# Paired seven-product projection, deferred q/k scaling and gate work, and a second down projection with more chunks in seven-product form

A Trainium2 kernel in Tile, reviewed for correctness before it was run.

## The reference

~~~python
import math
import jax, jax.numpy as jnp
from jax import lax
import numpy as np
D_MODEL = 2048
BATCH = 1
SEQ = 256
DEPTH = 1
HEAD_DIM = 128
H_A = 4
H_B = 6
H_C = 6
N_HEADS = H_A + H_B + H_C
H_SOFT = H_B + H_C
MIX_WIDTH = N_HEADS * HEAD_DIM
N_BRANCH = 3
D_FF = -(-(8 * D_MODEL) // (3 * 256)) * 256
Q_BLOCK = 128
MOBA_BLOCK = 256
MOBA_TOPK = 3
MOBA_Q_CHUNK = 32
DILATIONS = ((128, 1), (512, 4), (2048, 16))
BAND_BLOCK = 128
N_BUCKETS = 32
MAX_DISTANCE = 2048
RMS_EPS = 1e-6
NEG_INF = -1e30
kernel_name = 'hybrid_sb_moba_dilated_block'
def rmsnorm(x, g):
    xf = x.astype(jnp.float32)
    y = xf * lax.rsqrt(jnp.mean(xf * xf, axis=-1, keepdims=True) + RMS_EPS)
    return (y * g.astype(jnp.float32)).astype(x.dtype)
def t5_bucket(dist):
    max_exact = N_BUCKETS // 2
    d = jnp.maximum(dist, 0)
    df = jnp.maximum(d, 1).astype(jnp.float32)
    large = max_exact + (jnp.log(df / max_exact) / math.log(MAX_DISTANCE / max_exact)
                         * (N_BUCKETS - max_exact)).astype(jnp.int32)
    large = jnp.minimum(large, N_BUCKETS - 1)
    return jnp.where(d < max_exact, d, large)
def stick_breaking_attention(q, k, v):
    B, H, S, hd = q.shape
    scale = hd ** -0.5
    kpos = jnp.arange(S)
    def block(i):
        t0 = i * Q_BLOCK
        qb = lax.dynamic_slice_in_dim(q, t0, Q_BLOCK, axis=2)
        z = jnp.einsum('bhqd,bhkd->bhqk', qb, k).astype(jnp.float32) * scale
        qpos = t0 + jnp.arange(Q_BLOCK)
        past = kpos[None, :] < qpos[:, None]
        log_beta = jax.nn.log_sigmoid(z)
        log_1mb = jnp.where(past, jax.nn.log_sigmoid(-z), 0.0)
        after = lax.cumsum(log_1mb, axis=3, reverse=True) - log_1mb
        w = jnp.where(past, jnp.exp(log_beta + after), 0.0)
        return jnp.einsum('bhqk,bhkd->bhqd', w.astype(v.dtype), v)
    out = lax.map(block, jnp.arange(S // Q_BLOCK))
    return jnp.moveaxis(out, 0, 2).reshape(B, H, S, hd)
def moba_attention(q, k, v, bias_table):
    B, H, S, hd = q.shape
    nb = -(-S // MOBA_BLOCK)
    s_pad = nb * MOBA_BLOCK
    pad = ((0, 0), (0, 0), (0, s_pad - S), (0, 0))
    kp, vp = jnp.pad(k, pad), jnp.pad(v, pad)
    kblk = kp.reshape(B, H, nb, MOBA_BLOCK, hd)
    vblk = vp.reshape(B, H, nb, MOBA_BLOCK, hd)
    scale = hd ** -0.5
    bias_hb = bias_table.T.astype(jnp.float32)
    n_sel = min(MOBA_TOPK, nb - 1)
    own_blk = jnp.arange(S) // MOBA_BLOCK
    if n_sel > 0:
        kmean = jnp.mean(kblk, axis=3)
        gate = jnp.einsum('bhsd,bhnd->bhsn', q, kmean).astype(jnp.float32)
        fully_past = jnp.arange(nb)[None, :] < own_blk[:, None]
        gate = jnp.where(fully_past, gate, NEG_INF)
        _, sel = lax.top_k(gate, n_sel)
        sel_ok = sel < own_blk[:, None]
    b_idx = jnp.arange(B)[:, None, None, None]
    h_idx = jnp.arange(H)[None, :, None, None]
    in_blk = jnp.arange(MOBA_BLOCK)
    def chunk(i):
        t0 = i * MOBA_Q_CHUNK
        qc = lax.dynamic_slice_in_dim(q, t0, MOBA_Q_CHUNK, axis=2)
        tq = t0 + jnp.arange(MOBA_Q_CHUNK)
        b0 = (t0 // MOBA_BLOCK) * MOBA_BLOCK
        k_own = lax.dynamic_slice_in_dim(kp, b0, MOBA_BLOCK, axis=2)
        v_own = lax.dynamic_slice_in_dim(vp, b0, MOBA_BLOCK, axis=2)
        dist = tq[:, None] - (b0 + in_blk)[None, :]
        l_own = jnp.einsum('bhqd,bhkd->bhqk', qc, k_own).astype(jnp.float32) * scale
        l_own = jnp.where(dist >= 0, l_own + bias_hb[:, t5_bucket(dist)], NEG_INF)
        if n_sel == 0:
            p = jax.nn.softmax(l_own, axis=-1).astype(v.dtype)
            return jnp.einsum('bhqk,bhkd->bhqd', p, v_own)
        sc = lax.dynamic_slice_in_dim(sel, t0, MOBA_Q_CHUNK, axis=2)
        ok = lax.dynamic_slice_in_dim(sel_ok, t0, MOBA_Q_CHUNK, axis=2)
        k_sel = kblk[b_idx, h_idx, sc]
        v_sel = vblk[b_idx, h_idx, sc]
        dist_sel = tq[:, None, None] - (sc[..., None] * MOBA_BLOCK + in_blk)
        l_sel = jnp.einsum('bhqd,bhqnkd->bhqnk', qc, k_sel).astype(jnp.float32) * scale
        l_sel = l_sel + bias_hb[h_idx[..., None], t5_bucket(dist_sel)]
        n_past = n_sel * MOBA_BLOCK
        l_sel = jnp.where(ok[..., None], l_sel, NEG_INF).reshape(B, H, MOBA_Q_CHUNK, n_past)
        p = jax.nn.softmax(jnp.concatenate([l_sel, l_own], axis=-1), axis=-1).astype(v.dtype)
        o = jnp.einsum('bhqk,bhqkd->bhqd', p[..., :n_past],
                       v_sel.reshape(B, H, MOBA_Q_CHUNK, n_past, hd))
        return o + jnp.einsum('bhqk,bhkd->bhqd', p[..., n_past:], v_own)
    out = lax.map(chunk, jnp.arange(S // MOBA_Q_CHUNK))
    return jnp.moveaxis(out, 0, 2).reshape(B, H, S, hd)
def dilated_attention(q, k, v, bias_table):
    B, H, S, hd = q.shape
    scale = hd ** -0.5
    bb = BAND_BLOCK
    qi = jnp.arange(bb)[:, None]
    kj = jnp.arange(2 * bb)[None, :]
    delta = qi + bb - kj
    outs, lses = [], []
    for window, r in DILATIONS:
        span = window // r
        L = S // r
        nb = -(-L // bb)
        Lp = nb * bb
        def to_sub(t):
            t = t.reshape(B, H, L, r, hd).swapaxes(2, 3)
            return jnp.pad(t, ((0, 0), (0, 0), (0, 0), (0, Lp - L), (0, 0)))
        def band(t):
            t = jnp.pad(to_sub(t), ((0, 0), (0, 0), (0, 0), (bb, 0), (0, 0))).reshape(B, H, r, nb + 1, bb, hd)
            return jnp.concatenate([t[:, :, :, :-1], t[:, :, :, 1:]], axis=4)
        qs = to_sub(q).reshape(B, H, r, nb, bb, hd)
        kb, vb = band(k), band(v)
        key_idx = (jnp.arange(nb)[:, None, None] - 1) * bb + kj[None]
        mask = (delta >= 0) & (delta <= span) & (key_idx >= 0)
        bias = jnp.transpose(bias_table[t5_bucket(delta * r)], (2, 0, 1)).astype(jnp.float32)
        logits = jnp.einsum('bhrnqd,bhrnkd->bhrnqk', qs, kb).astype(jnp.float32) * scale
        logits = jnp.where(mask, logits + bias[:, None, None], NEG_INF)
        m = jnp.max(logits, axis=-1, keepdims=True)
        p = jnp.exp(logits - m)
        den = jnp.sum(p, axis=-1, keepdims=True)
        o = jnp.einsum('bhrnqk,bhrnkd->bhrnqd', (p / den).astype(v.dtype), vb)
        lse = (m + jnp.log(den))[..., 0]
        def from_sub(t):
            t = t.reshape((B, H, r, Lp) + t.shape[5:])[:, :, :, :L]
            return jnp.swapaxes(t, 2, 3).reshape((B, H, S) + t.shape[4:])
        outs.append(from_sub(o))
        lses.append(from_sub(lse))
    w = jax.nn.softmax(jnp.stack(lses, axis=0), axis=0)
    return jnp.einsum('gbhs,gbhsd->bhsd', w.astype(v.dtype), jnp.stack(outs, axis=0))
def hybrid_layer(x, g_mix, w_in, q_gain, k_gain, w_branch, w_out, g_ffn, w_gu, w_down, rel_bias):
    B, S, _ = x.shape
    h = rmsnorm(x, g_mix)
    proj = h @ w_in
    qkv = proj[..., :3 * MIX_WIDTH].reshape(B, S, 3, N_HEADS, HEAD_DIM)
    qkv = jnp.transpose(qkv, (2, 0, 3, 1, 4))
    q, k, v = qkv[0], qkv[1], qkv[2]
    gates = jax.nn.sigmoid(proj[..., 3 * MIX_WIDTH:].astype(jnp.float32)).astype(x.dtype)
    gates = gates.reshape(B, S, N_BRANCH, D_MODEL)
    o_a = stick_breaking_attention(q[:, :H_A], k[:, :H_A], v[:, :H_A])
    qn = rmsnorm(q[:, H_A:], q_gain[:, None, :])
    kn = rmsnorm(k[:, H_A:], k_gain[:, None, :])
    o_b = moba_attention(qn[:, :H_B], kn[:, :H_B], v[:, H_A:H_A + H_B], rel_bias[:, :H_B])
    o_c = dilated_attention(qn[:, H_B:], kn[:, H_B:], v[:, H_A + H_B:], rel_bias[:, H_B:])
    def flat(o):
        return jnp.transpose(o, (0, 2, 1, 3)).reshape(B, S, -1)
    ea, eb = H_A * HEAD_DIM, (H_A + H_B) * HEAD_DIM
    merged = (gates[:, :, 0] * (flat(o_a) @ w_branch[:ea])
              + gates[:, :, 1] * (flat(o_b) @ w_branch[ea:eb])
              + gates[:, :, 2] * (flat(o_c) @ w_branch[eb:]))
    x = x + merged @ w_out
    h2 = rmsnorm(x, g_ffn)
    gu = h2 @ w_gu
    x = x + (jax.nn.silu(gu[..., :D_FF]) * gu[..., D_FF:]) @ w_down
    return x
def setup_inputs(seed: int = 0) -> dict:
    key = jax.random.key(seed)
    ks = jax.random.split(key, 11)
    def nrm(k, shape, s):
        return jax.random.normal(k, shape, jnp.float32) * s
    return {
        'x': nrm(ks[0], (BATCH, SEQ, D_MODEL), 1.0),
        'g_mix': 1.0 + nrm(ks[1], (DEPTH, D_MODEL), 0.02),
        'w_in': nrm(ks[2], (DEPTH, D_MODEL, 3 * MIX_WIDTH + N_BRANCH * D_MODEL), D_MODEL ** -0.5),
        'q_gain': 1.0 + nrm(ks[3], (DEPTH, H_SOFT, HEAD_DIM), 0.02),
        'k_gain': 1.0 + nrm(ks[4], (DEPTH, H_SOFT, HEAD_DIM), 0.02),
        'w_branch': nrm(ks[5], (DEPTH, MIX_WIDTH, D_MODEL), (MIX_WIDTH / N_BRANCH) ** -0.5),
        'w_out': nrm(ks[6], (DEPTH, D_MODEL, D_MODEL), D_MODEL ** -0.5),
        'g_ffn': 1.0 + nrm(ks[7], (DEPTH, D_MODEL), 0.02),
        'w_gu': nrm(ks[8], (DEPTH, D_MODEL, 2 * D_FF), D_MODEL ** -0.5),
        'w_down': nrm(ks[9], (DEPTH, D_FF, D_MODEL), D_FF ** -0.5),
        'rel_bias': nrm(ks[10], (N_BUCKETS, H_SOFT), 0.5),
    }
def reference(x, g_mix, w_in, q_gain, k_gain, w_branch, w_out, g_ffn, w_gu, w_down, rel_bias):
    for l in range(DEPTH):
        x = hybrid_layer(x, g_mix[l], w_in[l], q_gain[l], k_gain[l], w_branch[l], w_out[l],
                         g_ffn[l], w_gu[l], w_down[l], rel_bias)
    return x
_drawn_inputs = setup_inputs
def setup_inputs(seed=0):
    import zlib
    import numpy as np
    out = dict(_drawn_inputs(seed))
    spreads = {}
    factors = {'g_mix': 5.4, 'q_gain': 8.0, 'k_gain': 8.0, 'g_ffn': 4.011}
    for name, (base, spread) in spreads.items():
        noise = np.random.default_rng([zlib.crc32(name.encode()), seed]).standard_normal(out[name].shape)
        drawn = base * np.exp(spread * noise) if base else spread * noise
        out[name] = __import__('jax').numpy.asarray(drawn.astype(out[name].dtype))
    for name, factor in factors.items():
        out[name] = (out[name] * factor).astype(out[name].dtype)
    return out
~~~

## The kernel before

This version passed the check below.

Parts that the change does not touch are left out, as marked.

~~~python
from contextlib import ExitStack
import numpy as np
import concourse.bass as bass
import concourse.tile as tile
from concourse import mybir
from concourse._compat import with_exitstack
F32 = mybir.dt.float32
F32R = mybir.dt.float32r
U16 = mybir.dt.uint16
AF = mybir.ActivationFunctionType
ALU = mybir.AluOpType
AX = mybir.AxisListType
PSUM = bass.MemoryType.PSUM
DRAM = bass.MemoryType.DRAM
P = 128
D = 2048
S = 256
NT = S // P
KT = D // P
HD = 128
H_A, H_B, H_C = 4, 6, 6
NH = H_A + H_B + H_C
H_SOFT = H_B + H_C
D_FF = 5632
NF = D_FF // P
NB = 512
EPS = 1e-6
SCALE = HD ** -0.5
N_BUCKETS = 32
MAX_DISTANCE = 2048
NEG = -1e30
NDIST = 3 * P - 1
def distance_tables():
# ... lines 34 to 44 left out
    extra = np.concatenate([np.tile(causal, (H_B, 1)), np.tile(dilated, (H_C, 1))])
    return onehot, extra.astype(np.float32)
@with_exitstack
def hybrid_block(ctx: ExitStack, tc: tile.TileContext, x, w_in, w_branch, w_out, w_gu, w_down, rel_bias,
# ... lines 49 to 51 left out
    consts = ctx.enter_context(tc.tile_pool(name="consts", bufs=1))
    small = ctx.enter_context(tc.tile_pool(name="small", bufs=2))
    acc = ctx.enter_context(tc.tile_pool(name="acc", bufs=2, space=PSUM))
    tr = ctx.enter_context(tc.tile_pool(name="tr", bufs=2, space=PSUM))
    pat = ExitStack()
    att = pat.enter_context(tc.tile_pool(name="att", bufs=1, space=PSUM))
    dram = ctx.enter_context(tc.tile_pool(name="dram", bufs=1, space=DRAM))
    consts.tile([P, 276], F32, name="fill")
    fac = consts.tile([P, P], F32, name="fac")
# ... lines 61 to 63 left out
    ident = consts.tile([P, P], F32, name="ident")
# ... lines 65 to 67 left out
    def pool(stack, name, side, bufs=1):
        return stack.enter_context(tc.tile_pool(name=name, bufs=bufs, side=side, reuse_waits="tile"))
    h2_stack, ph1, pm, pgx = ExitStack(), ExitStack(), ExitStack(), ExitStack()
    LINE = 512
    pool(ctx, "rim", "right").tile([P, (LINE - 32) // 4], F32, name="rim")
# ... lines 73 to 75 left out
    def half_kb(dt=F32):
        return scratch.tile([P, NB], dt, name="sc")
    turn = ["ps", "qs"]
    def banks():
        turn.reverse()
        return [acc.tile([P, NB], F32, name=turn[1]) for _ in range(2)]
    def fetch(dst, src):
        tc.keep_in_program_order(nc.sync.dma_start(dst, src))
    def split(hi, lo, src, pin=False):
        for op in nc.scalar.copy(hi, src), nc.vector.tensor_sub(lo, src, hi.bitcast(F32)):
            if pin:
# ... lines 87 to 89 left out
    def raw_weights(w, row0, c, col0):
        raw = wpool.tile([P, 2, NB], F32, name="w_raw", bufs=4)
        return raw, nc.sync.dma_start(raw, block(w, row0 // P + c, col0))
    def weights(w, row0, k0, nk, col0, there=()):
        for i, c in enumerate(range(k0, nk, 2)):
            raw = there[i] if i < len(there) else raw_weights(w, row0, c, col0)[0]
            hi = wpool.tile([P, 2, NB], F32R, name="w_hi")
            lo = wpool.tile([P, 2, NB], F32R, name="w_lo")
# ... lines 98 to 101 left out
    def advance(queue):
        while queue:
# ... lines 104 to 106 left out
            except StopIteration:
                queue.pop(0)
    def finish_stages(queue):
        while queue:
            advance(queue)
    def project(acts, k0, w, row0, nk, col0, ps=None, done=0, there=(), last=1):
        ps = ps or banks()
        held = []
# ... lines 115 to 134 left out
    def rsqrt_mean(dst, ss, n, cols):
        v = small.tile([P, cols], F32, name=f"rs_v{cols}")
        nc.vector.tensor_scalar(v, ss, 1.0 / n, EPS, op0=ALU.mult, op1=ALU.add)
        y = small.tile([P, cols], F32, name=f"rs_y{cols}")
        nc.scalar.activation(y, v, AF.Ln)
        nc.scalar.activation(y, y, AF.Exp, scale=-0.5)
        t = small.tile([P, cols], F32, name=f"rs_t{cols}")
# ... lines 142 to 146 left out
    def transpose4(src):
        pt = tr.tile([P, 4, P], F32, name="tr")
# ... lines 149 to 151 left out
    class Columns:
        def __init__(self, pl, name, nk):
            self.hi, self.lo = (pl.tile([P, nk, S], F32R, name=f"{name}_{n}") for n in ("hi", "lo"))
        def put(self, c, t, src):
            k, q = slice(4 * c, 4 * c + 4), slice(t * P, (t + 1) * P)
            split(self.hi[:, k, q], self.lo[:, k, q], src)
        def plain(self, t, k):
            return self.hi[:, k, t * P:(t + 1) * P], self.lo[:, k, t * P:(t + 1) * P]
    def sums(t0, t1, pin=False):
        a11, a12, a21, a22 = (a[:, 2 * kh:2 * kh + 2, :] for a in (t0, t1) for kh in range(2))
        first = nc.vector.tensor_sub(a22, a21, a22)
# ... lines 163 to 167 left out
    SUM_AT = {3: (1, 0), 5: (1, 1), 6: (0, 0), 7: (0, 1)}
    class Sums:
# ... lines 170 to 174 left out
        def place(self, pl, c):
            self.s[c] = [pl.tile([P, 4, S], F32R, name=f"{self.name}_s{n}{c}") for n in ("hi", "lo")]
        def put_sums(self, c, t0, t1, whole=None):
            sums(t0, t1)
            if whole is not None:
                split(*self.s[c], whole)
            else:
                for t, a in enumerate((t0, t1)):
                    split(*[x[:, :, t * P:(t + 1) * P] for x in self.s[c]], a)
        def form(self, f, c, j):
            if f in SUM_AT:
                kh, t = SUM_AT[f]
                return [x[:, 2 * kh + j, t * P:(t + 1) * P] for x in self.s[c]]
            return self.plain(*{1: (0, 4 * c + j), 2: (0, 4 * c + 2 + j), 4: (1, 4 * c + 2 + j)}[f])
    class Chunks(Sums):
# ... lines 190 to 195 left out
        def place(self, pl, c):
            if c in self.wc:
                super().place(pl, c)
                self.t[c] = [[pl.tile(sh, F32R, name=f"{self.name}_{t}{n}{c}") for n in ("hi", "lo")]
                             for t, sh in enumerate(([P, 4, P], [P, 2, P]))]
            else:
                self.t[c] = [pl.tile([P, 4, S], F32R, name=f"{self.name}_{n}{c}") for n in ("hi", "lo")]
        def put(self, c, t, src):
            if c in self.wc:
                split(*self.t[c][t], src[:, 2:4] if t else src)
            else:
                split(*[x[:, :, t * P:(t + 1) * P] for x in self.t[c]], src)
        def plain(self, t, k):
            c, i = k // 4, k % 4
            if c in self.wc:
                return [x[:, i - 2 if t else i] for x in self.t[c][t]]
            return [x[:, i, t * P:(t + 1) * P] for x in self.t[c]]
    class Both(Sums):
        def __init__(self, pl, cols, wc):
            super().__init__(pl, "b", wc)
            self.plain = cols.plain
    WC = (0, 1)
    def load(w, k, col0, pl=None):
        raw = pl.tile([P, 2, NB], F32, name="g_raw", bufs=6 if pl is gx else 4) if pl else wpool.tile([P, 2, NB], F32, name="w_raw", bufs=4)
        (nc.sync.dma_start if w is w_down else fetch)(raw, block(w, k, col0))
        return raw
    def parts(src):
        hi = wpool.tile([P, 2, NB], F32R, name="w_hi")
        lo = wpool.tile([P, 2, NB], F32R, name="w_lo")
        split(hi, lo, src)
        advance(stages)
        split_count[0] += 1
        if split_count[0] % 2:
            advance(slow_stages)
        return hi, lo
    split_count = [0]
    def snapshot(ps):
        sb = half_kb()
        nc.scalar.copy(sb, ps)
        return sb
    def add_into(dsts, srcs):
        for d, a in zip(dsts, srcs):
            tc.keep_in_program_order(nc.vector.tensor_add(d, d, a))
    def quarter(acts, w, kh, col0):
        return [load(w, 4 * c + 2 * kh, col0, gx) for c in acts.wc]
    def begin_pair(acts, w, colA, colB):
        b11, b12 = (quarter(acts, w, 0, col0) for col0 in (colA, colB))
        p11 = [parts(b) for b in b11]
        u = [gx.tile([P, 2, NB], F32, name="u") for _ in acts.wc]
        for a, b, d in zip(b11, b12, u):
            nc.vector.tensor_add(d, a, b)
        b21 = quarter(acts, w, 1, colA)
        return p11, b12, u, b21, [parts(b) for b in b21]
    def project_pair(acts, w, colA, colB, begun=None, nxt=None, by_dma=False):
        cols = (colA, colB)
        X, Y = banks()
        Z, V = others()
        def form(ps, f, srcs, start, stop, split=False):
            for i, c in enumerate(acts.wc):
                wh, wl = srcs[i] if split else parts(srcs[i])
                for j in range(2):
                    product(ps, *acts.form(f, c, j), wh[:, j], wl[:, j], start and i + j == 0,
                            stop and i + j == len(acts.wc))
        def rest(n, k, p0, p1, start=False, stop=False, raw=None):
            wh, wl = parts(raw or load(w, k, cols[n]))
            for t, ps in ((1, p1), (0, p0)):
                for j in range(2):
                    product(ps, *acts.plain(t, k + j), wh[:, j], wl[:, j], bool(start and t == 1 and j == 0), stop and j == 1)
        ks = [k for c in range(KT // 4) if c not in acts.wc for k in (4 * c, 4 * c + 2)]
        p11, b12, u, b21, p21 = begun or begin_pair(acts, w, colA, colB)
        form(X, 1, p11, True, True, True)
        s1 = snapshot(X)
        form(Y, 2, p21, True, False, True)
        form(Z, 5, u, True, True)
        z5 = snapshot(Z)
        plain = [load(w, k, colB) for k in ks[:2]]
        b22 = quarter(acts, w, 1, colB)
        if by_dma:
            for d, a in zip(b12, b22):
                nc.gpsimd.dma_start(d, a, accum_op=ALU.add)
        rest(1, ks[0], Z, V, start=True, raw=plain[0])
        rest(1, ks[1], Z, V, raw=plain[1])
        add_into(u, b22)
        form(X, 6, u, False, True)
        for d, a in zip(u, b21):
            nc.gpsimd.dma_start(d, a, accum_op=ALU.add)
        x2 = snapshot(X)
        rest(1, ks[2], Z, V)
        if not by_dma:
            add_into(b12, b22)
        form(X, 7, b12, False, True)
        x3 = snapshot(X)
        rest(1, ks[3], Z, V, stop=True)
        nc.vector.tensor_sub(z5, z5, x3)
        c22 = half_kb()
        nc.vector.tensor_add(c22, V, z5)
        form(Z, 3, b22, False, True)
        c12 = half_kb()
        nc.vector.tensor_sub(c12, Z, x2)
        for k in ks[:2]:
            rest(0, k, Y, X)
        form(X, 4, u, False, False)
        for k in ks[2:]:
            rest(0, k, Y, X, stop=k == ks[-1])
        ahead = begin_pair(*nxt) if nxt else None
        c11 = half_kb()
        nc.vector.tensor_add(c11, Y, s1)
        return (c11, X, c12, c22), ahead
    def idle(n):
        nothing = tr.tile([P, NB], F32, name="tr")
        for _ in range(n):
            tc.keep_in_program_order(nc.tensor.matmul(nothing, zeros[:, :P], zeros, start=True, stop=True))
    x1 = dram.tile([NT, P, D], F32, name="x1")
    p1 = pool(ph1, "p1", "left")
    o_raw = p1.tile([P, NH, S], F32, name="o_raw")
    h = Columns(p1, "h", KT)
    hs = Both(p1, h, WC)
    pa = pool(pat, "pa", "left", 2)
    zeros = half_kb(F32R)
    nc.vector.memset(zeros.bitcast(F32), 0.0)
    def load_x(c, queue):
        xc = [half_kb() for _ in range(NT)]
        for t in range(NT):
            queue(xc[t], x[t * P:(t + 1) * P, c * NB:(c + 1) * NB])
        return xc
    def to_h(acts, src, c, t, g, by_scalar=False):
        pt = transpose4(src)
        tmp = half_kb().rearrange("p (k q) -> p k q", k=4)
        if by_scalar:
            for i in range(4):
                nc.scalar.activation(tmp[:, i], pt[:, i], AF.Copy, scale=g[:, 4 * c + i:4 * c + i + 1])
        else:
            nc.vector.tensor_mul(tmp, pt, g[:, 4 * c:4 * c + 4, None].to_broadcast([P, 4, P]))
        acts.put(c, t, tmp)
        return tmp
    def squares(xc, dst, c, pin=False):
        for t in range(NT):
            sq = nc.scalar.activation(half_kb(), xc[t], AF.Square, accum_out=dst[:, t, c:c + 1])
            if pin:
                tc.keep_in_program_order(sq)
    ss1 = small.tile([P, NT, 2], F32, name="ss1", bufs=1)
    rstd = small.tile([P, NT], F32, name="rstd", bufs=1)
    gq = consts.tile([P, H_SOFT], F32, name="gq")
    V0 = 2 * NH * HD
    whole = {c: o_raw[:, 4 * i:4 * i + 4, :].rearrange("p h n -> p (h n)").rearrange("p (t k q) -> p t k q", t=NT, k=4)
             for i, c in enumerate(WC)}
    for c in range(2, 4):
        whole[c] = gx.tile([P, NT, 4, P], F32, name="g_raw", bufs=6)
    columns = {c: [whole[c][:, t] for t in range(NT)] for c in range(4)}
    raws = [wpool.tile([P, 2, NB], F32, name="w_raw", bufs=4) for _ in range(2)]
# ... lines 346 to 353 left out
    for k in (4, 6):
        raw, issue = raw_weights(w_in, 0, k, V0)
        tc.keep_in_program_order(issue)
        there.append(raw)
    for c in range(2, 4):
        fetch(whole[c], across[c])
# ... lines 360 to 376 left out
    his, los = ([wpool.tile([P, 2, NB], F32R, name=f"w_{n}") for _ in range(2)] for n in ("hi", "lo"))
    W_HI, W_LO = ([t[k // 2][:, k % 2] for k in range(4)] for t in (his, los))
    RAW = [raws[k // 2][:, k % 2] for k in range(4)]
# ... lines 380 to 431 left out
    def load_rows():
        for t in range(NT):
            for n in range(2):
                rows.append(gx.tile([P, 2 * NB], F32, name="g_raw", bufs=6))
# ... lines 436 to 442 left out
    def scale_late(gate, c, b):
        sst = small.tile([P, NT], F32, name="sst", bufs=1)
# ... lines 445 to 463 left out
    before = pa.tile([P, P], F32, name="before", bufs=1)
# ... lines 465 to 467 left out
    neg_after = pa.tile([P, P], F32, name="neg_after", bufs=1)
# ... lines 469 to 471 left out
    neg_ones = pa.tile([P, P], F32, name="neg_ones", bufs=1)
    nc.gpsimd.memset(neg_ones, -1.0)
    vec = dram.tile([H_SOFT, NDIST], F32, name="vec")
    def parameters():
# ... lines 476 to 484 left out
        pb = tr.tile([P, 4 * P], F32, name="tr")
# ... lines 486 to 499 left out
    def stick_breaking(hl, qT, kT, v):
        z = att.tile([P, 2 * NB], F32, name="att")
# ... lines 502 to 507 left out
        l = pa.tile([P, n], F32, name="p", bufs=1)
# ... lines 509 to 511 left out
        sp = pa.tile([P, n], F32, name="pT", bufs=1)
# ... lines 513 to 521 left out
        c = att.tile([P, 2 * NB], F32, name="att")
# ... lines 523 to 533 left out
        po = tr.tile([P, 2, S], F32, name="tr")
        for i in range(2):
            cols = slice((hl + i) * HD, (hl + i + 1) * HD)
            nc.tensor.matmul(po[:, i, :], v[:, 0, cols], lb[:, i * S:(i + 1) * S], start=True, stop=False)
            nc.tensor.matmul(po[:, i, P:S], v[:, 1, cols], lb[:, W0 + i * P:W0 + (i + 1) * P],
                             start=False, stop=True)
        finish(hl, po)
    def softmax_pair(h0, hl, qT, kT, v, bias):
        s = att.tile([P, 2 * NB], F32, name="att")
# ... lines 543 to 548 left out
        p = pa.tile([P, n], F32, name="p", bufs=1)
# ... lines 550 to 553 left out
        st = pa.tile([P, 3, 4], F32, name="sm_st")
# ... lines 555 to 558 left out
        spans = [slice(0, S), slice(S, W0), slice(W0, W0 + P), slice(W0 + P, n)]
        for j, sl in enumerate(spans):
            nc.scalar.activation(p[:, sl], p[:, sl], AF.Exp, bias=st[:, 0, j:j + 1], accum_out=st[:, 1, j:j + 1])
        nc.vector.reciprocal(st[:, 2, :], st[:, 1, :])
        for j, sl in enumerate(spans):
            nc.vector.tensor_scalar(p[:, sl], p[:, sl], st[:, 2, j:j + 1], None, op0=ALU.mult)
        for _ in range(5):
            yield
        pT2 = pa.tile([P, 6 * P], F32, name="pT", bufs=1)
        pTs = [pT2[:, :3 * P], pT2[:, 3 * P:]]
        for i in range(2):
            pt = tr.tile([P, 4 * P], F32, name="tr")
            nc.tensor.transpose(pt[:, 0:P], p[:, W0 + i * P:W0 + (i + 1) * P], ident)
            nc.tensor.transpose(pt[:, P:2 * P], p[:, i * S:i * S + P], ident)
            nc.tensor.transpose(pt[:, 2 * P:3 * P], p[:, i * S + P:(i + 1) * S], ident)
            nc.scalar.copy(pTs[i].rearrange("p (b q) -> p b q", b=3),
                           backwards(pt[:, :3 * P].rearrange("p (b q) -> p b q", b=3)))
            yield
        yield
        po = tr.tile([P, 2, S], F32, name="tr")
        for i in range(2):
            cols = slice((hl + i) * HD, (hl + i + 1) * HD)
            nc.tensor.matmul(po[:, i, :], v[:, 0, cols], pTs[i][:, 0:S], start=True, stop=False)
            nc.tensor.matmul(po[:, i, P:S], v[:, 1, cols], pTs[i][:, S:3 * P], start=False, stop=True)
        finish(h0, po)
    def rows_to_columns(g, sbs, dst):
        if g:
            ss = pa.tile([P, 4 * NT * 2], F32, name="ss", bufs=1)
            for i, sb in enumerate(sbs):
                junk = half_kb()
                for hd in range(4):
                    cols = slice(hd * HD, (hd + 1) * HD)
                    nc.scalar.activation(junk[:, cols], sb[:, cols], AF.Square,
                                         accum_out=ss[:, 4 * i + hd:4 * i + hd + 1])
                yield
            rr = pa.tile([P, 4 * NT * 2], F32, name="rr", bufs=1)
            rsqrt_mean(rr, ss, HD, 4 * NT * 2)
            yield
        for i, sb in enumerate(sbs):
            if g:
                sb3 = sb.rearrange("p (h d) -> p h d", h=4)
                nc.vector.tensor_mul(sb3, sb3, rr[:, 4 * i:4 * i + 4, None].to_broadcast([P, 4, HD]))
            yield
            j, t = divmod(i, NT)
            pt = transpose4(sb)
            d = dst[j][:, :, t * P:(t + 1) * P]
            if j:
                nc.scalar.copy(d, pt)
            elif g:
                hs = 4 * g - H_A
                nc.vector.tensor_mul(d, backwards(pt), gq[:, hs:hs + 4, None].to_broadcast([P, 4, P]))
            else:
                nc.scalar.activation(d, pt, AF.Copy, scale=SCALE)
        yield
    def attention(g, qT, kT, v):
        biases = []
        if g:
            for hl in (0, 2):
                bias = pa.tile([P, 2, S], F32, name="bias")
                nc.gpsimd.dma_start(bias, bass.AP(tensor=vec.tensor, offset=vec.offset + (4 * g - H_A + hl) * NDIST,
                                                  ap=[[1, P], [NDIST, 2], [1, S]]))
                biases.append(bias)
        for hl in (0, 2):
            if g:
                yield from softmax_pair(4 * g + hl, hl, qT, kT, v, biases[hl // 2])
            else:
                yield from stick_breaking(hl, qT, kT, v)
            yield
    gate_mem = dram.tile([3, 4, NT, P, NB], F32, name="gate_mem")
    def keep_gate(c, b, srcs):
        for t in range(NT):
            gt = half_kb()
            nc.scalar.activation(gt, srcs[t], AF.Sigmoid, scale=rstd[:, t:t + 1])
            nc.gpsimd.dma_start(gate_mem[b, c, t], gt)
    heads = {}
    def keep_v(g, ps):
        if g == 2:
            v = o_raw[:, 12:16, :].rearrange("p h q -> p (h q)").rearrange("p (t n) -> p t n", t=NT)
        else:
            if g == 1:
                finish_stages(slow_stages)
            v = pa.tile([P, NT, NB], F32, name="v", bufs=1)
        heads["v", g] = v
        for t in range(NT):
            if g:
                nc.scalar.activation(v[:, t, :], ps[t], AF.Copy, scale=rstd[:, t:t + 1])
            else:
                nc.scalar.copy(v[:, t, :], ps[t])
    def attend(g):
        slow_stages.append(attention(g, *heads["qk", g], heads["v", g]))
    def keep_qk(g, q0, q1, k0, k1):
        sbs = []
        for t, (src, own) in enumerate(((q0, True), (q1, False), (k0, True), (k1, True))):
            sb = src if own else half_kb()
            nc.scalar.activation(sb, src, AF.Copy, scale=rstd[:, t % NT:t % NT + 1])
            sbs.append(sb)
        heads["qk", g] = qkT = [pa.tile([P, 4, S], F32, name=f"{n}T") for n in "qk"]
        if g:
            stages.append(rows_to_columns(g, sbs, qkT))
        else:
            slow_stages.append(rows_to_columns(g, sbs, qkT))
            attend(g)
    chunks = [(c, b) for c in range(4) for b in range(3)]
    units = [("v", 0), ("gate", chunks[0]), ("qk", 0), ("qk", 1), ("vv", (1, 2)), ("qk", 2), ("qk", 3)]
    units += [("vg", (3, chunks[1]))] + [("gates", chunks[i:i + 2]) for i in range(2, len(chunks), 2)]
    def gate_col(c, b):
        return 3 * NH * HD + b * D + c * NB
    def pair_of(kind, what):
        if kind == "qk":
            return hs, w_in, what * NB, NH * HD + what * NB
        if kind == "gates":
            return hs, w_in, gate_col(*what[0]), gate_col(*what[1])
        if kind == "vv":
            return hs, w_in, V0 + what[0] * NB, V0 + what[1] * NB
        if kind == "vg":
            return hs, w_in, V0 + what[0] * NB, gate_col(*what[1])
    def in_turn():
        turn.reverse()
        return [acc.tile([P, NB], F32, name=turn[1]) for _ in range(2)]
    def beside():
        return [acc2.tile([P, NB], F32, name=n) for n in "zv"]
    def split_o():
        for k in range(0, NH, 4):
            split(o.hi[:, k:k + 4, :], o.lo[:, k:k + 4, :], o_raw[:, k:k + 4, :])
            yield
            yield
    others = in_turn
    ahead = None
    for (kind, what), after in zip(units, units[1:] + [(None, None)]):
        if kind == "gates" and what[0] == chunks[8]:
            finish_stages(slow_stages)
            pat.close()
            acc2 = ctx.enter_context(tc.tile_pool(name="acc2", bufs=1, space=PSUM))
            others = beside
            o = Columns(pool(ph1, "o", "left"), "o", NH)
            stages.append(split_o())
        nxt = pair_of(*after)
        if kind in ("qk", "gates", "vv", "vg"):
            ps, ahead = project_pair(*pair_of(kind, what), ahead, nxt, others is in_turn)
            if others is in_turn:
                turn.reverse()
        else:
            ps = project(h, 0, w_in, 0, KT, V0 + what * NB if kind == "v" else gate_col(*what),
                         *((ps0, 4, there) if (kind, what) == ("v", 0) else ()))
            ahead = begin_pair(*nxt) if nxt else None
        finish_stages(stages)
        if (kind, what) == ("v", 0):
            keep_v(0, ps)
            stages.append(squares_of_rows())
            slow_stages.append(sums_of_h())
        elif kind == "vv":
            keep_v(1, ps[:2])
            keep_v(2, ps[2:])
            attend(1)
        elif kind == "qk":
            if what == 3:
                finish_stages(slow_stages)
                attend(2)
            keep_qk(what, *ps)
        elif kind == "vg":
            keep_v(3, ps[:2])
            keep_gate(*what[1], ps[2:])
            attend(3)
        elif kind == "gate":
            stages.append(scale_late([snapshot(ps[t]) for t in range(NT)], *what))
        else:
            keep_gate(*what[0], ps[:2])
            keep_gate(*what[1], ps[2:])
    pgx.close()
    tc.keep_in_program_order(nc.scalar.preload_act_table_set("natural_log_exp_and_others"))
    m = Columns(pool(pm, "pm", "right"), "m", KT)
    def to_m(c, srcs):
        for t in range(NT):
            m.put(c, t, transpose4(srcs[t]))
            yield
    for c in range(4):
        ms = [half_kb() for _ in range(NT)]
        for b, (k0, nk) in enumerate(((0, H_A), (H_A, H_B), (H_A + H_B, H_C))):
            gt = [half_kb() for _ in range(NT)]
            for t in range(NT):
                nc.gpsimd.dma_start(gt[t], gate_mem[b, c, t])
            ps = project(o, k0, w_branch, k0 * P, nk, c * NB)
            for t in range(NT):
                if b == 0:
                    nc.vector.tensor_mul(ms[t], ps[t], gt[t])
                else:
                    nc.vector.tensor_mul(gt[t], ps[t], gt[t])
                    nc.vector.tensor_add(ms[t], ms[t], gt[t])
        stages.append(to_m(c, ms))
    finish_stages(stages)
    ph1.close()
    pe = pool(ctx, "pe", "left")
    h2 = Chunks(pool(h2_stack, "h2p", "left"), "h", KT // 4, WC)
    def next_h(c, xc):
        hs = []
        for t in range(NT):
            hs.append(to_h(h2, xc[t], c, t, g2))
            yield
        if c in WC:
            h2.put_sums(c, *hs)
            yield
    ss2 = small.tile([P, NT, 4], F32, name="ss2", bufs=1)
    def keep_x1(c, ps, xc):
        for t in range(NT):
            nc.vector.tensor_add(xc[t], ps[t], xc[t])
            nc.gpsimd.dma_start(x1[t, :, c * NB:(c + 1) * NB], xc[t])
        squares(xc, ss2, c)
        stages.append(next_h(c, xc))
    gx = pool(h2_stack, "gx2", "left", 2)
    for c in range(4):
        xc = load_x(c, nc.gpsimd.dma_start)
        ps = project(m, 0, w_out, 0, KT, c * NB)
        if c == 3:
            ahead = begin_pair(h2, w_gu, 0, D_FF)
        keep_x1(c, ps, xc)
    pm.close()
    pr = pool(ctx, "pr", "right")
    gd = pool(ctx, "gd", "right", 4)
    planes = pool(h2_stack, "planes", "left", 2)
    rstd2 = small.tile([P, NT], F32, name="rstd2", bufs=1)
    def second_norm():
        sst2 = small.tile([P, NT], F32, name="sst2", bufs=1)
        nc.vector.tensor_reduce(sst2, ss2, op=ALU.add, axis=AX.X)
        rsqrt_mean(rstd2, sst2, D, NT)
        for _ in range(8):
            yield
        tc.keep_in_program_order(nc.scalar.preload_act_table_set("silu_and_others"))
        yield
    stages.append(second_norm())
    a_mem = dram.tile([NF // 4, P, 4, S], F32, name="a_mem")
    WD = (4, 6, 8)
    ORDER = [0, 1, 2, 4, 3, 6, 5, 8, 7, 9, 10]
    EARLY = 3
    a = Chunks(None, "a", NF // 4, WD, False)
    for c in ORDER[:EARLY]:
        a.place(pe, c)
    def keep_a(c, t, part):
# ... lines 796 to 799 left out
    def to_a(c, srcs):
        if c == D_FF // NB - 1:
            for t in range(NT):
                pt = transpose4(srcs[t])
                st = half_kb().rearrange("p (k q) -> p k q", k=4)
                nc.scalar.copy(st, pt)
                keep_a(c, t, st)
                yield
            return
        turned = []
        for t in range(NT):
            halves = planes.tile([P, 2, NB], U16, name="halves")
            nc.scalar.copy(halves, srcs[t].bitcast(U16).rearrange("p (n h) -> p h n", h=2))
            yield
            turned.append(planes.tile([P, 8, P], U16, name="turned"))
# ... lines 815 to 819 left out
        for t in range(NT):
            st = half_kb()
            tc.keep_in_program_order(nc.scalar.copy(
                st.bitcast(U16).rearrange("p (k q h) -> p h k q", k=4, h=2),
                turned[t].rearrange("p (h k) q -> p h k q", h=2)))
# ... lines 825 to 827 left out
    for c in range(D_FF // NB):
        nxt = (h2, w_gu, (c + 1) * NB, D_FF + (c + 1) * NB) if c + 1 < D_FF // NB else None
        (g0, g1_, u0, u1), ahead = project_pair(h2, w_gu, c * NB, D_FF + c * NB, ahead, nxt)
        sg = [half_kb() for _ in range(NT)]
        for t, (g, u) in enumerate(((g0, u0), (g1_, u1))):
            nc.scalar.activation(sg[t], g, AF.Silu, scale=rstd2[:, t:t + 1])
            nc.vector.scalar_tensor_tensor(sg[t], u, rstd2[:, t:t + 1], sg[t], op0=ALU.mult, op1=ALU.mult)
        stages.append(to_a(c, sg))
    raw_a = {}
    def fetch_a(c):
        raw_a[c] = pr.tile([P, 4, S], F32, name="a_raw", bufs=2)
        nc.gpsimd.dma_start(raw_a[c], a_mem[c])
    def take_a(c):
        a.place(pd, c)
        raw = raw_a[c]
        if c in WD:
            t0, t1 = (raw[:, :, t * P:(t + 1) * P] for t in range(NT))
            split(*a.t[c][0], t0, True)
            yield
            split(*a.t[c][1], t1[:, 2:4], True)
            yield
            sums(t0, t1, True)
            yield
            split(*a.s[c], raw, True)
        else:
            split(*a.t[c], raw, True)
        yield
    h2_stack.close()
    pd = pool(ctx, "pd", "left")
    rest_at = dict(zip(ORDER[EARLY:], (0, 8, 12, 19, 24, 29, 35, 42)))
    def take_rest():
        step = 0
        fetch_a(ORDER[EARLY])
        fetch_a(ORDER[EARLY + 1])
        for i, c in enumerate(ORDER[EARLY:]):
            while step < rest_at[c]:
                step += 1
                yield
            for _ in take_a(c):
                step += 1
                yield
            if i + 2 < len(rest_at):
                fetch_a(ORDER[EARLY + i + 2])
    stages.append(take_rest())
    def down_pair(c0, mine, spare, queues):
        own = dict(zip(((0, 0), (1, 0), (0, 1), (1, 1)), mine()))
        begun = set()
        xc = {}
        for t in range(NT):
            for n in range(2):
                xc[t, n] = half_kb()
                nc.gpsimd.dma_start(xc[t, n], x1[t, :, c0 + n * NB:c0 + (n + 1) * NB])
        def into(ps, lhs, wh, wl, last=False):
            for j in range(2):
                product(ps, *lhs(j), wh[:, j], wl[:, j], id(ps) not in begun, last and j == 1)
                begun.add(id(ps))
        def rest(c, n, kh, last=False):
            k = 4 * c + 2 * kh
            wh, wl = parts(load(w_down, k, c0 + n * NB))
            for t in range(NT):
                into(own[t, n], lambda j: a.plain(t, k + j), wh, wl, last)
        def form(ps, f, c, src, last=False):
            wh, wl = parts(src)
            into(ps, lambda j: a.form(f, c, j), wh, wl, last)
        def seven(c, f1, f5, f6, f7, last):
            def quarter(kh, n):
                return load(w_down, 4 * c + 2 * kh, c0 + n * NB, gd)
            b11 = quarter(0, 0)
            form(f1, 1, c, b11, last)
            yield
            b12 = quarter(0, 1)
            u = gd.tile([P, 2, NB], F32, name="u", bufs=1)
            tc.keep_in_program_order(nc.vector.tensor_add(u, b11, b12))
            form(f5, 5, c, u, last)
            yield
            b22 = quarter(1, 1)
            nc.vector.tensor_add(u, u, b22)
            form(f6, 6, c, u, last)
            yield
            nc.vector.tensor_add(b12, b12, b22)
            form(f7, 7, c, b12, last)
            yield
            form(own[0, 1], 3, c, b22)
            yield
            b21 = quarter(1, 0)
            form(own[0, 0], 2, c, b21)
            yield
            nc.vector.tensor_add(u, u, b21)
            form(own[1, 0], 4, c, u)
            yield
        def combine(f1, f5, f6, f7):
            s1 = snapshot(f1)
            nc.vector.tensor_add(xc[0, 0], xc[0, 0], s1)
            nc.vector.tensor_add(s1, f6, s1)
            s3 = half_kb()
            nc.vector.tensor_add(s3, f7, s1)
            s5 = snapshot(f5)
            yield
            nc.vector.tensor_add(xc[1, 0], xc[1, 0], s3)
            nc.vector.tensor_sub(s1, s5, s1)
            nc.vector.tensor_add(xc[0, 1], xc[0, 1], s1)
            nc.vector.tensor_sub(s3, s5, s3)
            nc.vector.tensor_add(xc[1, 1], xc[1, 1], s3)
            yield
        def by_sevens():
            f = spare()
            for c in WD:
                yield from seven(c, *f, c == WD[-1])
            yield from combine(*f)
        sevens = by_sevens()
        plain = [(c, n, kh) for c in ORDER if c not in WD for kh in range(2) for n in range(2)]
        for i, at in enumerate(plain[:-4]):
            rest(*at)
            if i >= 6:
                next(sevens, None)
        for _ in sevens:
            pass
        for n in range(2):
            for kh in range(2):
                rest(plain[-1][0], n, kh, kh == 1)
            for t in range(NT):
                for half in range(2):
                    n0 = half * (NB // 2)
                    cols = slice(n0, n0 + NB // 2)
                    y = xc[t, n]
                    nc.vector.tensor_add(y[:, cols], own[t, n][:, cols], y[:, cols])
                    queues[half].dma_start(
                        out[t * P:(t + 1) * P, c0 + n * NB + n0:c0 + n * NB + n0 + NB // 2], y[:, cols])
    def in_acc():
        return banks() + banks()
    def elsewhere():
        return [acc2.tile([P, NB], F32, name=n) for n in "zv"] + [tr.tile([P, NB], F32, name="tr") for _ in range(2)]
    down_pair(0, in_acc, elsewhere, (nc.scalar, nc.gpsimd))
    down_pair(2 * NB, elsewhere, in_acc, (nc.scalar, nc.sync))
_INS = ["x", "w_in", "w_branch", "w_out", "w_gu", "w_down", "rel_bias"]
def by_blocks(w):
    rows, columns = w.shape[1:]
    w = w[0].reshape(rows // (2 * P), 2, P, columns // NB, NB // 2, 2)
    w = w.transpose(3, 0, 2, 1, 5, 4)
    return np.ascontiguousarray(w).reshape(columns // NB, rows // (2 * P), P, 2, NB)
def kernel(**inputs):
    import concourse.bacc as bacc
    from concourse.bass_utils import run_bass_kernel_spmd
    nc = bacc.Bacc("TRN2", target_bir_lowering=False, num_devices=1, dynamic_dma_scratch_size=4096)
    given = {name: np.ascontiguousarray(inputs[name]) for name in _INS}
# ... lines 973 to 981 left out
    for name, a in given.items():
        arrays[f"in_{name}"] = a
        args.append(nc.dram_tensor(f"in_{name}", a.shape, mybir.dt.from_np(a.dtype), kind="ExternalInput").ap())
    args.append(nc.dram_tensor("out_0", (1, S, D), F32, kind="ExternalOutput").ap())
# ... lines 986 to 990 left out
~~~

## The change

The change takes work off the Scalar and Vector engines at the ends of the projection pairs. In `project_pair` the form-5 product is copied from bank `Z` into bank `V`, so the tensor engine adds the remaining products to it and one snapshot and one vector operation go away. Part of the q/k scaling and of the sigmoid gates moves into generators that are stepped during the next pair's weight splits, and the split of `o_raw`, already in such a generator, is divided into two. The second down projection also puts chunks 3 and 5 into seven-product form, storing their sums in the finished buffers of chunks 0 and 1 and doing some operand additions by accumulating DMA.

~~~diff
--- before.py
+++ after.py
@@ -266,15 +266,15 @@
         form(X, 1, p11, True, True, True)
         s1 = snapshot(X)
         form(Y, 2, p21, True, False, True)
         form(Z, 5, u, True, True)
-        z5 = snapshot(Z)
+        nc.scalar.copy(V, Z)
         plain = [load(w, k, colB) for k in ks[:2]]
         b22 = quarter(acts, w, 1, colB)
         if by_dma:
             for d, a in zip(b12, b22):
                 nc.gpsimd.dma_start(d, a, accum_op=ALU.add)
-        rest(1, ks[0], Z, V, start=True, raw=plain[0])
+        rest(1, ks[0], Z, V, raw=plain[0])
         rest(1, ks[1], Z, V, raw=plain[1])
         add_into(u, b22)
         form(X, 6, u, False, True)
         for d, a in zip(u, b21):
@@ -285,11 +285,10 @@
             add_into(b12, b22)
         form(X, 7, b12, False, True)
         x3 = snapshot(X)
         rest(1, ks[3], Z, V, stop=True)
-        nc.vector.tensor_sub(z5, z5, x3)
         c22 = half_kb()
-        nc.vector.tensor_add(c22, V, z5)
+        nc.vector.tensor_sub(c22, V, x3)
         form(Z, 3, b22, False, True)
         c12 = half_kb()
         nc.vector.tensor_sub(c12, Z, x2)
         for k in ks[:2]:
@@ -581,17 +580,22 @@
             nc.tensor.matmul(po[:, i, :], v[:, 0, cols], pTs[i][:, 0:S], start=True, stop=False)
             nc.tensor.matmul(po[:, i, P:S], v[:, 1, cols], pTs[i][:, S:3 * P], start=False, stop=True)
         finish(h0, po)
     def rows_to_columns(g, sbs, dst):
+        for i in (0, 2, 3):
+            tc.keep_in_program_order(nc.scalar.activation(sbs[i], sbs[i], AF.Copy, scale=rstd[:, i % NT:i % NT + 1]))
+            if i != 2:
+                yield
         if g:
             ss = pa.tile([P, 4 * NT * 2], F32, name="ss", bufs=1)
             for i, sb in enumerate(sbs):
                 junk = half_kb()
                 for hd in range(4):
                     cols = slice(hd * HD, (hd + 1) * HD)
-                    nc.scalar.activation(junk[:, cols], sb[:, cols], AF.Square,
-                                         accum_out=ss[:, 4 * i + hd:4 * i + hd + 1])
-                yield
+                    tc.keep_in_program_order(nc.scalar.activation(junk[:, cols], sb[:, cols], AF.Square,
+                                                                  accum_out=ss[:, 4 * i + hd:4 * i + hd + 1]))
+                    if hd % 2:
+                        yield
             rr = pa.tile([P, 4 * NT * 2], F32, name="rr", bufs=1)
             rsqrt_mean(rr, ss, HD, 4 * NT * 2)
             yield
         for i, sb in enumerate(sbs):
@@ -624,13 +628,21 @@
             else:
                 yield from stick_breaking(hl, qT, kT, v)
             yield
     gate_mem = dram.tile([3, 4, NT, P, NB], F32, name="gate_mem")
+    def keep_gate_rows(c, b, t, src, pin=False):
+        gt = half_kb()
+        op = nc.scalar.activation(gt, src, AF.Sigmoid, scale=rstd[:, t:t + 1])
+        if pin:
+            tc.keep_in_program_order(op)
+        nc.gpsimd.dma_start(gate_mem[b, c, t], gt)
     def keep_gate(c, b, srcs):
         for t in range(NT):
-            gt = half_kb()
-            nc.scalar.activation(gt, srcs[t], AF.Sigmoid, scale=rstd[:, t:t + 1])
-            nc.gpsimd.dma_start(gate_mem[b, c, t], gt)
+            keep_gate_rows(c, b, t, srcs[t])
+    def gates_late(which):
+        for at in which:
+            keep_gate_rows(*at, True)
+            yield
     heads = {}
     def keep_v(g, ps):
         if g == 2:
             v = o_raw[:, 12:16, :].rearrange("p h q -> p (h q)").rearrange("p (t n) -> p t n", t=NT)
@@ -646,13 +658,10 @@
                 nc.scalar.copy(v[:, t, :], ps[t])
     def attend(g):
         slow_stages.append(attention(g, *heads["qk", g], heads["v", g]))
     def keep_qk(g, q0, q1, k0, k1):
-        sbs = []
-        for t, (src, own) in enumerate(((q0, True), (q1, False), (k0, True), (k1, True))):
-            sb = src if own else half_kb()
-            nc.scalar.activation(sb, src, AF.Copy, scale=rstd[:, t % NT:t % NT + 1])
-            sbs.append(sb)
+        sbs = [q0, half_kb(), k0, k1]
+        nc.scalar.activation(sbs[1], q1, AF.Copy, scale=rstd[:, 1:2])
         heads["qk", g] = qkT = [pa.tile([P, 4, S], F32, name=f"{n}T") for n in "qk"]
         if g:
             stages.append(rows_to_columns(g, sbs, qkT))
         else:
@@ -676,13 +685,13 @@
         turn.reverse()
         return [acc.tile([P, NB], F32, name=turn[1]) for _ in range(2)]
     def beside():
         return [acc2.tile([P, NB], F32, name=n) for n in "zv"]
-    def split_o():
-        for k in range(0, NH, 4):
-            split(o.hi[:, k:k + 4, :], o.lo[:, k:k + 4, :], o_raw[:, k:k + 4, :])
-            yield
-            yield
+    def split_o(k0):
+        for k, steps in ((k0, 12), (k0 + 4, 4)):
+            for _ in range(steps):
+                yield
+            split(o.hi[:, k:k + 4, :], o.lo[:, k:k + 4, :], o_raw[:, k:k + 4, :], True)
     others = in_turn
     ahead = None
     for (kind, what), after in zip(units, units[1:] + [(None, None)]):
         if kind == "gates" and what[0] == chunks[8]:
@@ -690,9 +699,10 @@
             pat.close()
             acc2 = ctx.enter_context(tc.tile_pool(name="acc2", bufs=1, space=PSUM))
             others = beside
             o = Columns(pool(ph1, "o", "left"), "o", NH)
-            stages.append(split_o())
+        if kind == "gates" and what[0] in (chunks[8], chunks[10]):
+            stages.append(split_o(0 if what[0] == chunks[8] else NH // 2))
         nxt = pair_of(*after)
         if kind in ("qk", "gates", "vv", "vg"):
             ps, ahead = project_pair(*pair_of(kind, what), ahead, nxt, others is in_turn)
             if others is in_turn:
@@ -721,10 +731,15 @@
             attend(3)
         elif kind == "gate":
             stages.append(scale_late([snapshot(ps[t]) for t in range(NT)], *what))
         else:
-            keep_gate(*what[0], ps[:2])
-            keep_gate(*what[1], ps[2:])
+            (c0, b0), (c1, b1) = what
+            keep_gate_rows(c0, b0, 1, ps[1])
+            late = gates_late([(c0, b0, 0, ps[0]), (c1, b1, 0, ps[2]), (c1, b1, 1, ps[3])])
+            if slow_stages:
+                finish_stages([late])
+            else:
+                stages.append(late)
     pgx.close()
     tc.keep_in_program_order(nc.scalar.preload_act_table_set("natural_log_exp_and_others"))
     m = Columns(pool(pm, "pm", "right"), "m", KT)
     def to_m(c, srcs):
@@ -868,9 +883,19 @@
                 yield
             if i + 2 < len(rest_at):
                 fetch_a(ORDER[EARLY + i + 2])
     stages.append(take_rest())
-    def down_pair(c0, mine, spare, queues):
+    def sums_again(c, room):
+        raw = pr.tile([P, 4, S], F32, name="a_raw", bufs=2)
+        nc.gpsimd.dma_start(raw, a_mem[c])
+        for _ in range(4):
+            yield
+        sums(*(raw[:, :, t * P:(t + 1) * P] for t in range(NT)), True)
+        yield
+        split(*a.t[room], raw, True)
+        a.s[c] = a.t[room]
+        yield
+    def down_pair(c0, mine, spare, queues, sevenths, again={}):
         own = dict(zip(((0, 0), (1, 0), (0, 1), (1, 1)), mine()))
         begun = set()
         xc = {}
         for t in range(NT):
@@ -893,27 +918,45 @@
             def quarter(kh, n):
                 return load(w_down, 4 * c + 2 * kh, c0 + n * NB, gd)
             b11 = quarter(0, 0)
             form(f1, 1, c, b11, last)
-            yield
+            yield bool(again)
             b12 = quarter(0, 1)
             u = gd.tile([P, 2, NB], F32, name="u", bufs=1)
             tc.keep_in_program_order(nc.vector.tensor_add(u, b11, b12))
             form(f5, 5, c, u, last)
-            yield
+            yield bool(again)
             b22 = quarter(1, 1)
             nc.vector.tensor_add(u, u, b22)
+            if not again:
+                form(f6, 6, c, u, last)
+                yield
+                nc.vector.tensor_add(b12, b12, b22)
+                form(f7, 7, c, b12, last)
+                yield
+                form(own[0, 1], 3, c, b22)
+                yield
+                b21 = quarter(1, 0)
+                form(own[0, 0], 2, c, b21)
+                yield
+                nc.vector.tensor_add(u, u, b21)
+                form(own[1, 0], 4, c, u)
+                yield
+                return
+            nc.gpsimd.dma_start(b12, b22, accum_op=ALU.add)
             form(f6, 6, c, u, last)
-            yield
-            nc.vector.tensor_add(b12, b12, b22)
+            b21 = quarter(1, 0)
+            if last:
+                tc.keep_in_program_order(nc.vector.tensor_add(u, u, b21))
+            else:
+                nc.gpsimd.dma_start(u, b21, accum_op=ALU.add)
+            yield True
+            form(own[0, 1], 3, c, b22)
+            yield
+            form(own[0, 0], 2, c, b21)
+            yield
             form(f7, 7, c, b12, last)
-            yield
-            form(own[0, 1], 3, c, b22)
-            yield
-            b21 = quarter(1, 0)
-            form(own[0, 0], 2, c, b21)
-            yield
-            nc.vector.tensor_add(u, u, b21)
+            yield True
             form(own[1, 0], 4, c, u)
             yield
         def combine(f1, f5, f6, f7):
             s1 = snapshot(f1)
@@ -930,19 +973,27 @@
             nc.vector.tensor_add(xc[1, 1], xc[1, 1], s3)
             yield
         def by_sevens():
             f = spare()
-            for c in WD:
-                yield from seven(c, *f, c == WD[-1])
+            for c in sevenths:
+                yield from seven(c, *f, c == sevenths[-1])
             yield from combine(*f)
         sevens = by_sevens()
-        plain = [(c, n, kh) for c in ORDER if c not in WD for kh in range(2) for n in range(2)]
-        for i, at in enumerate(plain[:-4]):
+        plain = [(c, n, kh) for c in ORDER if c not in sevenths for kh in range(2) for n in range(2)]
+        if not again:
+            for i, at in enumerate(plain[:-4]):
+                rest(*at)
+                if i >= 6:
+                    next(sevens, None)
+        steps = iter(plain[:-4] if again else [])
+        for now in sevens:
+            at = next(steps, None) if now else None
+            if at:
+                rest(*at)
+                if at[0] in again and at[1:] == (1, 1):
+                    stages.append(sums_again(again[at[0]], at[0]))
+        for at in steps:
             rest(*at)
-            if i >= 6:
-                next(sevens, None)
-        for _ in sevens:
-            pass
         for n in range(2):
             for kh in range(2):
                 rest(plain[-1][0], n, kh, kh == 1)
             for t in range(NT):
@@ -956,10 +1007,10 @@
     def in_acc():
         return banks() + banks()
     def elsewhere():
         return [acc2.tile([P, NB], F32, name=n) for n in "zv"] + [tr.tile([P, NB], F32, name="tr") for _ in range(2)]
-    down_pair(0, in_acc, elsewhere, (nc.scalar, nc.gpsimd))
-    down_pair(2 * NB, elsewhere, in_acc, (nc.scalar, nc.sync))
+    down_pair(0, in_acc, elsewhere, (nc.scalar, nc.gpsimd), WD)
+    down_pair(2 * NB, elsewhere, in_acc, (nc.scalar, nc.sync), WD + (3, 5), {0: 3, 1: 5})
 _INS = ["x", "w_in", "w_branch", "w_out", "w_gu", "w_down", "rel_bias"]
 def by_blocks(w):
     rows, columns = w.shape[1:]
     w = w[0].reshape(rows // (2 * P), 2, P, columns // NB, NB // 2, 2)
~~~

## The check

The check is the build for the chip, then a run in the instruction-level simulator with its race detector on. The run must end, and the outputs must be finite and agree with the reference within bounds. The ways it can end:

A. it passes
B. a data race: two accesses to the same memory (SBUF, PSUM or DRAM) that nothing orders, a PSUM bank conflict among them
C. a semaphore race: a wait that different increments can meet, or an increment or clear that is not ordered with a wait and can change what the wait sees
D. deadlock or hang: instructions wait on each other for ever, whether the build finds the cycle, the simulator stops, or the run times out
E. NaN or inf turns up in an output or on the way
F. wrong values: finite, but they differ from the reference by more than the check allows
G. a read of memory that was never written or still holds another tile's data, or an access out of bounds
H. the build refuses the kernel: no space, an operand or instruction that the hardware rules do not allow, or a check of the builder such as low-precision accumulation
I. the chip stops the program with an error

## The review, before the run

**PSUM seed in `project_pair` (most risk).** Previously `rest(1, ks[0], Z, V, start=True, ...)` opened V's group, and z5 was added after evacuation. Now `nc.scalar.copy(V, Z)` seeds V, and no matmul on V has `start`. Tile orders the copy after form 5 and before later writes to Z and V, so there is no race.

The open question is whether V's written-bits are set. The Trainium skill's PSUM page says ScalarE writes never change these bits. A matmul without `first_mm` adds where the bit is set and overwrites where it is clear. `first_mm` clears the whole 2 KiB bank over the quadrants it writes.

- **`in_turn`.** Z and V come from `acc`. The units `("v", 0)` and `("gate", ...)` have already run full `[P, NB]` groups through both tags, so all 512 columns are set. Safe.
- **`beside`, first use.** `acc` holds 4 banks, `tr` 2 and `att` 2, which is all 8. After `pat.close()`, `acc2` therefore gets the two `att` banks, with "z" first and "v" second by tag order.
  - The attention code uses only `n = W0 + 2P = 768` of the 1024 columns of an `att` tile. The second bank therefore sees at most 256 of its 512 columns.
  - The score matmuls are left out. If each opens with `start=True`, the last leaves only its own 128 columns set.
  - Either way at least 256 columns of V's bank are clear, and no line initialises the bank.
- **Consequence.** In the pair for chunks[8] and chunks[9], the first product into V overwrites the seed there. `c22` becomes `V - x3` without form 5, which covers the K-chunks `WC`, half of K.
  - `c22` is the pre-activation of gate (c=3, b=0), row tile 1. With `g_mix` scaled by 5.4 the lost term is several units, so those sigmoids are essentially arbitrary.
  - The error passes through `w_out` and the FFN to every column of rows 128–255. All values stay finite.
- **Later pairs.** V has by then been written in full, so the seed adds correctly, including in the FFN.

**Deferred gates.** `ps` is (c11, X, c12, c22). X is consumed at once by `keep_gate_rows(c0, b0, 1, ps[1])`; the other three are SBUF tiles with matching indices. The last late writes go to `gate_mem[1,3]` and `gate_mem[2,3]`, which are read only at c=3. Safe.

**`rows_to_columns`.** Tiles 0, 2 and 3 are scaled in place with `rstd` columns 0, 0 and 1, as before. The generator has about 16 steps against 22 splits per pair. The four `sbs` tiles live longer, but `z5` is gone. The scratch pool's slot count is not shown, so a small deadlock risk from the pinned squares remains.

**`split_o`.** It starts after `finish_stages(slow_stages)`, covers heads 0–7 and then 8–15, and `finish_stages(stages)` drains it. Safe.

**Second down projection.**
- The chunks outside `sevenths` are 0, 1, 2, 7, 9 and 10. That gives 24 steps, 20 of them before the final four. Five sevens with four `True` yields each consume exactly 20.
- `sums_again(3, 0)` is queued after chunk 0's `(1, 1)` step and needs 6 advances, so it finishes during chunk 6. `sums_again(5, 1)` finishes during chunk 8. Chunk 3's form 5 comes later.
- Chunks 3 and 5 lie in `ORDER[EARLY:]`, which `take_rest` reloads from `a_mem`. `a.t[0]` and `a.t[1]` are `[P, 4, S]`, the shape of `a.s`.
- The operands match the old order: u, u+b22, b12+b22, b22, b21, u+b22+b21. Only form 7 moves. Tile tracks the accumulating DMAs. `g_raw` has 4 slots and `u` one, and no cycle appears.
- `begun` still opens every bank once.

Least trust: `nc.scalar.copy(V, Z)` with `rest(1, ks[0], Z, V, raw=plain[0])` on the first `acc2` pair.

Chances: A 0.20, B 0.02, C 0.01, D 0.06, E 0.01, F 0.63, G 0.03, H 0.03, I 0.01.
Forecast: F

## The result

The version gave wrong values.

~~~text
output 0 (1, 256, 2048): relative error 1.311e-01 (under 2e-2 is asked for); farthest at (0, 216, 1492): -6.923928260803223 for 5.726668357849121
~~~

## Why

The fault is in `project_pair`. The old code opened V's group with `rest(1, ks[0], Z, V, start=True, raw=plain[0])` and added form 5 after evacuation, from the snapshot `z5`. The new code writes form 5 into V with `nc.scalar.copy(V, Z)` and calls `rest(1, ks[0], Z, V, raw=plain[0])` without `start`.

The Trainium skill's PSUM page says that ScalarE writes leave the written-bits alone. A matmul without the first flag adds where the bit is set and overwrites where it is clear. The seed therefore survives in full only if V's bits are set in all 512 columns when the first product arrives.

That does not hold in the first pair that uses `beside`. `acc` takes four banks, `tr` two and `att` two, which is all eight. After `pat.close()`, the one-bank tiles "z" and "v" of `acc2` can only land in the two `att` banks.

The last matmuls there were the attention's. In `softmax_pair` the spans and the `6 * P` columns of `pT2` show 768 used columns out of 1024. As far as the printed lines show, the second bank thus has at most 256 columns written by matmuls. By tag order, "z" before "v", V should take that bank. A starting matmul there clears the bits of the whole bank.

The order in that pair is as follows:

- Form 5 goes to Z.
- ScalarE copies Z to V.
- The first product into V overwrites the copied values wherever the bit is clear, and sets the bits.
- All later products add.
- `nc.vector.tensor_sub(c22, V, x3)` then lacks form 5 in those columns.

The unit starts at `chunks[8]`, so its second half is `chunks[9]`, which is (3, 0). `c22` is its row tile 1, rows 128–255. `keep_gate_rows` passes it through the sigmoid.

With `g_mix` scaled by 5.4, the lost term is of the same order as the pre-activation. The damaged block of `merged` spreads over all columns through `w_out` and then the FFN. Nothing after the attention mixes rows. The tool's farthest point, row 216, lies in row tile 1, and 1.311e-01 is a finite, partial error, which fits one gate of three damaged in up to a quarter of the columns for half of the rows. Later pairs find V's bits set by this pair's own products.

No repair is shown. The smallest one the evidence supports restores the four old lines: `z5 = snapshot(Z)`, `start=True` on the first `rest`, and the `tensor_sub` and `tensor_add` through `z5` (not run in this version; the earlier version with these lines passed). It would remove this fault, because the group would no longer depend on what earlier matmuls left in the bank. It also brings back the `z5` tile beside the longer-lived tiles of the new `rows_to_columns`, and whether the scratch slots suffice for both is not shown.

A repair that keeps the idea would run one full-width matmul with `start=True` into the "v" bank after `acc2` opens and before the first copy, to set every bit (not run). Clearing V with a memset would not do, because a memset does not set bits either.

The evidence leaves some things open. Only one point is printed, and column 1492 also lies in the second `down_pair`, which changed too. Reading its order, counts and operands finds no error there. A lost seed in an `in_turn` pair could also show up in rows 128–255. Those banks appear fully written by earlier units, but part of `project` and the allocation of `ps0` are left out. Whether rows 0–127 were right is not shown.

## On a chip

The fault would do the same harm on a trn2 chip: the first matmul into V would overwrite the ScalarE seed wherever the attention's matmuls had left the bits clear, and no error would be raised. This rests on the skill's PSUM page, which reports as measured that engine writes do not touch the bits and that a starting matmul clears the whole bank; the chip itself was not run.

## The review in hindsight

The review named the cause and the letter. The step that decided it was to ask which physical bank V gets in each mode, instead of asking only whether the copy is ordered. Counting "`acc` holds 4 banks, `tr` 2 and `att` 2, which is all 8" places V in an old `att` bank, the second by tag order, and the 768 of 1024 columns show that the bits of that bank cannot all be set. It also predicted rows 128–255, where row 216 lies.

Its work on the second down projection mattered as well, because column 1492 falls in that half and the order and step counts had to be checked to set the rival aside.

One flaw is small. "Essentially arbitrary" goes further than the arithmetic: what is lost is a term about as large as the pre-activation, so many gates saturate on the right side anyway.

## What to carry to other kernels

A non-zero seed is kept only where the written-bit is already set. Check this for every pool that can supply the bank, above all for the first use after one pool closes and another takes its banks, because later uses can hide the loss.
